# A change to a kernel

A Trainium2 kernel in raw Bass. Each change is traced through the code before it is run; then its result is given, and at the end why.

## The inputs

From the reference program:

~~~python
D_MODEL = 1024
BATCH = 1
SEQ = 256
DEPTH = 2
SSD_HEADS = 16
SSD_HEAD_DIM = 64
SSD_WIDTH = SSD_HEADS * SSD_HEAD_DIM
SSD_GROUPS = 4
SSD_STATE = 128
CONV_K = 4
SSD_CHUNK = 128
CONV_DIM = SSD_WIDTH + 2 * SSD_GROUPS * SSD_STATE
ATT_HEADS = 16
ATT_HEAD_DIM = 64
ATT_WIDTH = ATT_HEADS * ATT_HEAD_DIM
ATT_BRANCHES = ((128, 1), (512, 4), (2048, 16))
BAND_BLOCK = 128
MIX_WIDTH = SSD_WIDTH + ATT_WIDTH
IN_PROJ = SSD_WIDTH + CONV_DIM + SSD_HEADS + 3 * ATT_WIDTH
D_FF = 2816
EPS = 1e-6
DEPTH_2 = 1
CONV_DIM_2 = 512
CONV_WIDTH = 31
GLA_HEADS = 4
GLA_DK = 128
GLA_DV = 256
GLA_LOWRANK = 16
GLA_TAU = 16.0
GLA_CHUNK = 64
QK_DIM = GLA_HEADS * GLA_DK
V_DIM = GLA_HEADS * GLA_DV
N_BRANCH = 2
N_GROUPS = 4
EXPERTS_PER_GROUP = 8
N_EXPERTS = N_GROUPS * EXPERTS_PER_GROUP
TOP_K = 2
D_EXPERT = 512
N_MOD = 6
IN_SIZES = (2 * CONV_DIM_2, QK_DIM, QK_DIM, V_DIM, V_DIM, GLA_LOWRANK, N_BRANCH * D_MODEL)
_drawn_inputs = setup_inputs
def setup_inputs(seed=0):
    out = dict(first_inputs(seed))
    for name, value in second_inputs(seed + 1).items():
        if name != "x":
            out[name + "_2"] = value
    return out
def setup_inputs(seed=0):
    import zlib
    import numpy as np
    out = dict(_drawn_inputs(seed))
    spreads = {}
    factors = {'ffn1_norm': 3.5,
     'd_skip': 5.963,
     'ssd_norm': 3.205,
     'q_norm': 8.0,
     'k_norm': 8.0,
     'ffn2_norm': 5.293,
     'b_ada_2': 4.612,
     'g_norm1_2': 6.376,
     'b_dw_2': 64.0,
     'g_conv_ln_2': 64.0,
     'b_conv_ln_2': 200.0,
     'b_conv_pw_2': 157.92,
     'w_a2_2': 3.524,
     'b_a2_2': 34.582,
     'g_gla_norm_2': 8.0,
     'g_norm2_2': 5.044,
     'b_router_g_2': 22.965,
     'b_router_e_2': 80.078}
    for name, (base, spread) in spreads.items():
        noise = np.random.default_rng([zlib.crc32(name.encode()), seed]).standard_normal(out[name].shape)
        drawn = base * np.exp(spread * noise) if base else spread * noise
        out[name] = __import__('jax').numpy.asarray(drawn.astype(out[name].dtype))
    for name, factor in factors.items():
        out[name] = (out[name] * factor).astype(out[name].dtype)
    return out
~~~

## The kernel

This version passes the check below. Parts that the changes do not touch are left out, as marked.

~~~python
import itertools
from contextlib import ExitStack
import concourse.bass as bass
from concourse import mybir
import numpy as np
F32 = mybir.dt.float32
F32R = mybir.dt.float32r
U32 = mybir.dt.uint32
ALU = mybir.AluOpType
ACT = mybir.ActivationFunctionType
AX_X = mybir.AxisListType.X
P = 128
SEQ = 256
NT = SEQ // P
D = 1024
KD = D // P
DEPTH = 2
# ... lines 18 to 20 left out
HEADS = 16
# ... lines 22 to 25 left out
XBC = 2048
NX = XBC // P
# ... lines 28 to 47 left out
N_PROJ2 = 24
N_GROUPS = 4
PER_GROUP = 8
EXPERTS = N_GROUPS * PER_GROUP
D_EXPERT = 512
CPE = D_EXPERT // P
CAP = 64
LEVELS = (64, 32, 16, 8, 4, 2, 1)
PIECES = 8
SH1, SC1, GA1, SH2, SC2, GA2, SHF, SCF = range(PIECES)
B_ADA, B_C, B_N1, B_N2, B_NF, B_PW, B_GLA, B_DW, B_LG, B_LB, B_A2 = 0, 64, 72, 80, 88, 96, 104, 112, 116, 120, 124
N_COLC = CONV_W * NC2
K_ID, K_TRI, K_NEG, K_CNT, K_IOTA = 0, 128, 256, 640, 1024
N_CONST = 1088
def constants():
    t = np.arange(P)[:, None]
    out = [np.eye(P), (np.arange(P)[:, None] <= np.arange(P)[None, :])]
    cnts = []
    for tile, keys in ((0, P), (1, 2 * P)):
        d = t + tile * P - np.arange(keys)[None, :]
        cnts.append(sum(((d >= 0) & (d % r == 0) & (d // r <= BACK)).astype(np.float32) for r in DILATIONS))
    cnt = np.concatenate(cnts, 1)
    iota = np.broadcast_to(np.arange(CAP) + 1.0, (P, CAP))
    return np.ascontiguousarray(np.concatenate(out + [np.where(cnt > 0, 0.0, NEG), cnt, iota], 1).astype(np.float32))
def pair_masks():
    j, i = np.arange(P)[:, None], np.arange(P)[None, :]
    out = [(j // (2 * s) == i // (2 * s)) & (j % (2 * s) < s) & (i % (2 * s) >= s) for s in LEVELS] + [j == i]
    return np.ascontiguousarray(np.concatenate(out, 1).astype(np.float32))
class Order:
    def __init__(self, phases):
        self.first, n = {}, 0
        for name, uses in phases:
            self.first[name] = n
            n += uses
        self.total = n
    def __getitem__(self, name):
        return self.first[name]
def attention_fills():
    order = []
    for h in range(HEADS + 2):
        if h < HEADS:
            order.append(("S", h))
        if h >= 2:
# ... lines 91 to 98 stand in the diff
    fills = []
    slots, rows_d = [], []
    for l in range(DEPTH):
        fills += [(("norm", 3 * l), 4)] + [(("mod", 4 * l - 1), 1)] * l
        fills += [(("ffn", 2 * l), NF)] + [("params", 4)] * (not l)
        fills += [(("norm", 3 * l + 1), 4), (("mod", 4 * l), 1),
                  (("xbc", l), 8), (("dt", l), 1), (("z", l, 0), 1), (("xt", l), 4), (("bt", l), 1),
                  (("z", l, 1), 1), (("z", l, 2), 1), (("acum", l), 1), (("z", l, 3), 1), (("cb", l), 2)]
# ... lines 107 to 113 stand in the diff
    U1 = 3 * DEPTH
    A1 = 4 * DEPTH
    fills += [(("mod", 4 * DEPTH - 1), 1), (("norm", U1), 4), ("modt", 1), ("shift", 1), ("a1", 1), (("qk2", 0), 1), ("a2", 2)]
    fills += [(("qk2", j), 1) for j in range(1, 4)]
    for k in range(len(LEVELS) + 1):
        fills += [(("pc" if k < 4 else "v2", k % 4), 1), (("pairs", k), 2)]
    fills += [(("r", 0), 1), ("cross", 1), (("r", 1), 1), ("o", GH), (("r", 2), 1), (("r", 3), 1), ("osum", 2)]
    fills += [(("gates", j), 1) for j in range(4)] + [("mean", 1), (("gates", 4), 1), ("var", 1)]
    fills += [(("gates", j), 1) for j in range(5, 8)]
    fills += [(("pwa", 0), 1), (("pwb", 0), 1), (("pwa", 1), 1), (("pwb", 1), 1), ("ygla", 4), (("norm", U1 + 1), 4), ("router", 2),
              ("count", 1), ("moe", 7 + EXPERTS // 2 * 16)]
    slots += [("win2", N_PROJ2), ("pw", 2), ("glao", 4), ("wout2", 4), ("moe", EXPERTS * CPE)]
    rows_d += [("moe", EXPERTS * CPE)]
# ... lines 127 to 132 stand in the diff
            return ctx.enter_context(nc.sbuf_tensor(name, shape, dt))
        def sem(name):
            return ctx.enter_context(nc.semaphore(name))
        with nc.sbuf_tensor("ring", [P, SLOTS, SLOT], F32) as ring, \
                nc.sbuf_tensor("ring_d", [P, SLOTS, SLOT_D], F32) as ring_d, \
                nc.sbuf_tensor("arena", [P, ARENA], F32) as arena:
            pass
        A_V2, A_PC, A_RT, A_OSQ = 6144, 8192, 10240, 26368
        rings = SLOTS * SLOT + SLOTS * SLOT_D
        with nc.sbuf_tensor("pad_v2", [P, rings + A_V2], F32), nc.sbuf_tensor("in_v2", [P, KD, SEQ], F32R) as in_v2, \
                nc.sbuf_tensor("in_pc", [P, KD, SEQ], F32R) as in_pc, \
                nc.sbuf_tensor("in_rT", [P, KD, SEQ], F32R) as in_rT, \
                nc.sbuf_tensor("pad_osq", [P, A_OSQ - A_RT - KD * SEQ], F32), \
                nc.sbuf_tensor("u2l", [P, KD, SEQ], F32R) as u2l:
            pass
        ring_low = sb("ring_low", [P, SLOTS, SLOT], F32R)
        ring_d_low = sb("ring_d_low", [P, SLOTS, SLOT_D], F32R)
        low_at = [0]
        def beside(to):
            if to > low_at[0]:
                sb(f"pad{to}", [P, to - low_at[0]])
            low_at[0] = to
        def over(name, shape):
            low_at[0] += int(np.prod(shape))
            return sb(name, [P] + shape, F32R)
        A_HIGH = 2 * 2 * SEQ + NT * D
        A_HID = A_HIGH + NX * (SEQ + CONV_K - 1) + NX * SEQ + 3 * NT * D
        A_X = A_HIGH + NX * (SEQ + CONV_K - 1) + NX * SEQ + 4 * NT * D
        beside(2 * 2 * SEQ)
        ue = over("ue", [KD, 2, 2 * CAP])
        assert low_at[0] == A_HIGH
        high_b = over("high_b", [SLOTS, SLOT])
        high_r = over("high_r", [SLOTS, SLOT_D])
        A_OUT = low_at[0]
        beside(A_HID)
        hidh, hidl = over("hidh", [2, SEQ]), over("hidl", [2, SEQ])
        beside(A_X)
        xh, xl = over("xh", [KD, SEQ]), over("xl", [KD, SEQ])
        beside(ARENA)
        x = sb("x", [P, NT, D])
        x_rows = x[:, :, :]
        xnT = sb("xnT", [P, KD, SEQ])
        konst = sb("konst", [P, N_CONST])
        ones = sb("ones", [P, P])
        cola = sb("cola", [P, 2, N_COLA])
        heads3 = sb("heads3", [P, 3, DEPTH, HEADS])
        wdt = sb("wdt", [P, DEPTH, KD, HEADS])
# ... lines 180 to 185 left out
        mod = sb("mod", [P, PIECES, KD])
        gains = sb("gains", [P, 3, KD])
        cact = sb("cact", [P, KD])
        first = sb("first", [P, 2, KD])
        row_rstd = sb("row_rstd", [P, SEQ])
        N_PARAMS = 3 + 1 + DEPTH * 8 + 12 + 1 + 1 + 1 + 2 + 2
# ... lines 192 to 208 left out
        xraw = part([NX, SEQ + CONV_K - 1])
        after = at[0]
# ... lines 211 to 215 left out
        xc = part([NX, SEQ])
        after = at[0]
# ... lines 218 to 242 left out
        ada = part([D])
# ... lines 244 to 355 left out
        conv_done = sem("conv_done")
# ... lines 357 to 370 left out
        ysd_ready = sem("ysd_ready")
# ... lines 372 to 380 left out
        ada_used = sem("ada_used")
        pool_step = sem("pool_step")
# ... lines 383 to 454 left out
        SPLIT += [(RING["win", l] + 8 - X_SPLIT, 16 + X_SPLIT) for l in range(DEPTH)]
# ... lines 456 to 517 left out
        def _(sp):
# ... lines 519 to 529 left out
            def load_down(n0, i, j, down, row):
                claim_d(n0, i, j)
                s = (n0 + j) % SLOTS
                sp.dma_start(ring_d[:, s, :], down[bass.ds(row, P), :]).then_inc(loaded_d[s], LOAD)
# ... lines 534 to 562 left out
            for l in range(DEPTH):
# ... lines 564 to 614 left out
        def _(pe):
# ... lines 616 to 837 left out
                        mm = pe.matmul(b[:, gg * BLK:(gg + 1) * BLK], xc[:, 12 + g, P:SEQ], prev[:, g, :],
                                       start=True, stop=True)
                    mm.then_inc(filled, 1)
                project(l, FILL["v", l, 3], 15)
            def attention_and_out(l, a):
                m0 = FILL["att", l]
                n0 = RING["wout", l]
                def scores(h):
                    rows64 = slice(h % 2 * HD, h % 2 * HD + HD)
                    q, k = (turned_qk(part_, h // 2)[rows64, :] for part_ in range(2))
                    b = claim_bank(m0 + AF["S", h])
                    pe.matmul(b[:, 0:P], q[:, 0:P], k[:, 0:P], start=True, stop=True)
                    pe.matmul(b[:, P:3 * P], q[:, P:SEQ], k, start=True, stop=True).then_inc(filled, 1)
                def turn_weights(h):
                    pe.wait_ge(p_ready, HEADS * l + h + 1)
                    b = claim_bank(m0 + AF["T", h])
                    for c in range(3):
                        mm = pe.transpose(b[:, c * P:(c + 1) * P], sp3[:, h % 3, c * P:(c + 1) * P], ident)
                    mm.then_inc(filled, 1)
                def values(h):
                    pe.wait_ge(pt_ready, HEADS * l + h + 1)
                    b = bank_of(m0 + AF["T", h])
                    for t, c, key in ((0, 0, 0), (1, 1, 0), (1, 2, 1)):
                        mm = pe.matmul(b[:, 3 * P + t * HD:3 * P + (t + 1) * HD], pT[:, h % 2, c * P:(c + 1) * P],
                                       v[:, key, h * HD:(h + 1) * HD], start=(key == 0), stop=(key == t),
                                       skip_group_check=True)
                    mm.then_inc(av_done, 1)
                def turn_values(q):
                    for h in range(4 * q, 4 * q + 4):
                        wait_drained(pe, m0 + AF["T", h])
                    turn(m0 + AF["Y", q] - q, yatt, [q])
                def out_rows(k, halves=range(2)):
                    n = n0 + k // 2
                    if k >= KD:
                        wait_drained(pe, m0 + AF["Y", (k - KD) // 2])
                    wait_slot(n)
                    w = rows_part(n)
                    for c in halves:
                        for t in range(NT):
                            mm = pe.matmul(acc[:, t, c * 512:(c + 1) * 512], yT[:, k, t * P:(t + 1) * P],
                                           w[:, k % 2, c * 512:(c + 1) * 512], start=(k == 0), stop=(k == 15),
                                           skip_group_check=True)
                    return mm
# ... lines 881 to 887 stand in the diff
                    wait_drained(pe, FILL["qkt", l] + q)
                for h in range(HEADS + 3):
                    if h < HEADS:
                        scores(h)
                    if 2 <= h < HEADS + 2:
# ... lines 893 to 898 stand in the diff
                        pe.wait_ge(acc_free, a)
                        for q in range(4):
                            wait_drained(pe, FILL["yt", l] + q)
                    if h in UNITS:
                        mm = out_rows(UNITS[h])
                        if UNITS[h] % 2:
                            mm.then_inc(freed[(n0 + UNITS[h] // 2) % SLOTS], 1)
                turn_values(3)
                out_rows(14, [0])
                out_rows(15, [0]).then_inc(acc_half, 1)
                out_rows(14, [1])
                out_rows(15, [1]).then_inc(freed[(n0 + 7) % SLOTS], 1)
            def modulation(p):
                pe.wait_ge(ada_ready, p + 1)
                b = claim_bank(FILL["mod", p])
                for k in range(KD):
                    mm = pe.matmul(b[:, k:k + 1], ada[:, k * P:(k + 1) * P], ones[:, 0:1], start=True, stop=True)
                mm.then_inc(filled, 1)
            def w_in2():
                n0 = RING["win2"]
                b = claim_bank(FILL["a1"])
                for k in range(KD):
                    mm = pe.matmul(b[0:RANK, 0:SEQ], wa1[:, k, :], xnT[:, k, :], start=(k == 0), stop=(k == KD - 1))
                mm.then_inc(filled, 1)
                for j in range(4):
                    cols_split(FILL["qk2", j], j)
                    if j == 0:
                        wait_drained(pe, FILL["a1"])
                        for q in range(2):
                            b = claim_bank(FILL["a2"] + q)
                            for hh in range(2):
                                h = 2 * q + hh
                                mm = pe.matmul(b[:, hh * SEQ:(hh + 1) * SEQ], wa2[:, h * DK:(h + 1) * DK],
                                               a1T[0:RANK, :], start=True, stop=True)
                            mm.then_inc(filled, 1)
                for k in range(len(LEVELS) + 1):
                    if k < 4:
                        cols_split(FILL["pc", k], 4 + k)
                    else:
                        toks_out(FILL["v2", k - 4], n0 + 4 + k, 0, 0)
                    pairs(k)
                cols_split(FILL["r", 0], 12)
                cross()
                cols_split(FILL["r", 1], 13)
# ... lines 943 to 1026 left out
            def turned_columns():
                pe.wait_ge(gains_ready, 1)
                b = claim_bank(FILL["modt"])
                pe.transpose(b[0:PIECES * KD, 0:P], mod[:, :, :].rearrange("p a b -> p (a b)"), ident)
# ... lines 1031 to 1033 left out
                for k in range(KD):
                    mm = pe.matmul(b[:, 0:N_GROUPS + EXPERTS], mod[:, SH2, k:k + 1].to_broadcast([P, P]),
# ... lines 1036 to 1097 left out
            def gathered_experts():
# ... lines 1099 to 1156 left out
                g0 = 2 * DEPTH * NF
# ... lines 1158 to 1240 left out
            for l in range(DEPTH):
                turn_rows(3 * l)
                if l:
                    modulation(4 * l - 1)
# ... lines 1245 to 1248 left out
                modulation(4 * l)
# ... lines 1250 to 1252 left out
                modulation(4 * l + 2)
                ffn(2 * l + 1, 4 * l + 3, 3 * l + 2)
            modulation(4 * DEPTH - 1)
# ... lines 1256 to 1271 left out
        def _(pool):
            def load(p, k):
                w, col = (d["w_ada_2"][0], p * D) if p < 6 else (d["w_ada_f_2"], (p - 6) * D)
                pool.dma_start(w_ada[:, k % 2, :], w[k * P:(k + 1) * P, col:col + D]).then_inc(ada_in[k % 2], 16)
            def line(src):
                return src.rearrange("(k p) -> k p", p=P)
            for i, name in enumerate(("dt_bias", "a_log", "d_skip")):
                pool.dma_start(heads3[:, i, :, :], d[name].partition_broadcast(P)).then_inc(params_in, 16)
            pool.dma_start(wdt[:, :, :, :].rearrange("p l k h -> p (l k) h"),
                          d["w_in"][:, :, D + XBC:D + XBC + HEADS].rearrange("l (k p) h -> p (l k) h", p=P)).then_inc(params_in, 16)
            for l in range(DEPTH):
                for col, src in ((C_FFN1, line(d["ffn1_norm"][l])), (C_MIX, line(d["mix_norm"][l])),
                                 (C_FFN2, line(d["ffn2_norm"][l])),
                                 (C_CW, d["conv_w"][l].rearrange("k (c p) -> (k c) p", p=P)),
                                 (C_CB, line(d["conv_b"][l])), (C_SSD, line(d["ssd_norm"][l]))):
                    k = src.shape[0]
                    pool.dma_start(rows[col:col + k, l, :], src).then_inc(params_in, 16)
                for col, name in ((C_QN, "q_norm"), (C_KN, "k_norm")):
                    src = d[name][l:l + 1, :].unsqueeze(1).to_broadcast([1, 2, HD])
                    pool.dma_start(rows[col:col + 1, l, :].rearrange("a (b c) -> a b c", b=2), src).then_inc(params_in, 16)
            for col, src in ((B_ADA, d["b_ada_2"][0]), (B_ADA + 48, d["b_ada_f_2"]), (B_C, d["c_2"][0]),
                             (B_N1, d["g_norm1_2"][0]), (B_N2, d["g_norm2_2"][0]), (B_NF, d["g_final_2"]),
                             (B_PW, d["b_conv_pw_2"][0]), (B_GLA, d["g_gla_norm_2"][0]), (B_DW, d["b_dw_2"][0]),
                             (B_LG, d["g_conv_ln_2"][0]), (B_LB, d["b_conv_ln_2"][0]), (B_A2, d["b_a2_2"][0])):
                src = line(src)
                pool.dma_start(rows[col:col + src.shape[0], 2, :], src).then_inc(params_in, 16)
            pool.dma_start(rows[0:N_COLC, 3, :], d["w_dw_2"][0, :, 0, :].rearrange("k (c p) -> (k c) p", p=P))\
                .then_inc(params_in, 16)
            pool.dma_start(wa1[:, :, :], d["w_in_2"][0, :, A0:A0 + RANK].rearrange("(k p) r -> p k r", p=P))\
                .then_inc(params_in, 16)
            pool.dma_start(wa2[:, :], d["w_a2_2"][0]).then_inc(params_in, 16)
            for a, b, name in ((0, N_GROUPS, "g"), (N_GROUPS, N_GROUPS + EXPERTS, "e")):
                pool.dma_start(wr[:, :, a:b], d[f"w_router_{name}_2"][0].rearrange("(k p) r -> p k r", p=P))\
                    .then_inc(params_in, 16)
                pool.dma_start(br[:, a:b], d[f"b_router_{name}_2"][0].partition_broadcast(P)).then_inc(params_in, 16)
            pool.wait_ge(cact_ready, 1)
            load(0, 0)
            load(0, 1)
            for p in range(PIECES):
                for k in range(KD):
                    u = p * KD + k
                    pool.wait_ge(ada_in[k % 2], 16 * (u // 2 + 1))
                    row = w_ada[:, k % 2, :]
                    if k == 0:
# ... lines 1316 to 1328 stand in the diff
                pool.nop().then_inc(ada_ready, 1)
            pool.wait_ge(modt_ready, 1)
            pool.dma_start(rows_d2[0:PIECES * KD, :], modt[0:PIECES * KD, 0:P]).then_inc(rows_out, 16)
            pool.dma_start(rows_d2[PIECES * KD:, :], modt[0:3 * KD, P:2 * P]).then_inc(rows_out, 16)
            pool.wait_ge(rows_out, 32)
            pool.wait_ge(og_ready, 1)
            wait_slot_read(pool, RING["pw"] + 1)
            for i, (row, dst) in enumerate(((GA1, garow), (PIECES + 1, g1row), (SH2, shrow), (GA2, rowf[:, 0, :]),
                                            (PIECES + 2, rowf[:, 1, :]), (SHF, rowf[:, 2, :]))):
                pool.dma_start(dst, rows_d2[row * KD:(row + 1) * KD, :].rearrange("k p -> (k p)").partition_broadcast(P))\
                    .then_inc(rows_in if i else garow_in, 16)
            pool.wait_ge(rows_in, 5 * 16)
            pool.wait_ge(acc_free, A1 + 1)
            for t in range(NT):
                pool.tensor_tensor(token(t), by_part(x[:, t, :]), by_part(g1row), ALU.mult).then_inc(gained, 1)
                if t == 0:
                    pool.memset(selT, 0.0)
                    pool.memset(out_e, 0.0).then_inc(zeroed, 1)
        @block.scalar
        def _(act):
            n = [0]
            def step(ins):
                n[0] += 1
                ins.then_inc(act_step, 1)
                return n[0]
            for i, src in enumerate((d["ffn1_norm"][0], d["c_2"][0])):
                act.dma_start(first_rows[i * KD:(i + 1) * KD, :], src.rearrange("(k p) -> k p", p=P))\
                    .then_inc(first_in, 16)
            act.dma_start(konst[:, :], d["consts"]).then_inc(konst_in, 16)
            act.wait_ge(first_turned, 1)
            act.activation(first[:, :, :].rearrange("p a b -> p (a b)"), acc[:, 1, 512:512 + 2 * KD], ACT.Copy)\
                .then_inc(first_ready, 1)
            act.wait_ge(first_ready, 1)
            act.activation(cact[:, :], first[:, 1, :], ACT.Silu).then_inc(cact_ready, 1)
            def norm(u, gain, dst=xnT, shift=None):
                act.wait_ge(var_ready, u + 1)
                act.activation(std, ss, ACT.Sqrt).then_inc(std_ready, 1)
                if gain:
                    turned(FILL["norm", u], (0, 2), dst, 0, gain, shift)
            def rows_high(u, gain):
                for q in range(4):
                    wait_filled(act, FILL["norm", u] + q)
                    b = bank_of(FILL["norm", u] + q)
                    for kk in range(2):
# ... lines 1373 to 1390 left out
            def turned(m0, groups, dst, first, gain, shift=None):
                for q in groups:
                    wait_filled(act, m0 + q)
                    b = bank_of(m0 + q)
                    for kk in range(2):
                        k = 2 * q + kk
                        src = b[:, kk * SEQ:(kk + 1) * SEQ]
                        if shift:
                            ins = act.activation(dst[:, first + k, :], src, ACT.Identity, scale=gain(k), bias=shift(k))
                        else:
                            ins = act.mul(dst[:, first + k, :], src, gain(k))
# ... lines 1402 to 1430 left out
            def ssd_and_projections(l):
# ... lines 1432 to 1443 left out
                def conv_silu(q):
                    act.wait_ge(conv_done, NX * l + 4 * (q + 1))
# ... lines 1446 to 1504 left out
                for part_, col in ((0, C_QN), (1, C_KN)):
                    for q in range(4):
                        m = FILL["qkt", l] + 4 * part_ + q
# ... lines 1508 to 1513 left out
            def attention(l):
                m0 = FILL["att", l]
# ... lines 1516 to 1722 left out
            for l in range(DEPTH):
                for g in range(2 if l else 1):
                    high_block(RING["ffn", 2 * l], 0, g)
                rows_high(3 * l, lambda k: cola[:, l, C_FFN1 + k:C_FFN1 + k + 1] if l else first[:, 0, k:k + 1])
# ... lines 1727 to 1738 left out
                turned(FILL["yt", l], (0, 2), yT, 0, lambda k: cola[:, l, C_SSD + k:C_SSD + k + 1])
# ... lines 1740 to 1744 left out
            wait_summed(act, ROWD["ffn", 2 * DEPTH - 1], 0, NF - 1)
            act.dma_start(masks.rearrange("p a b -> p (a b)"), d["masks"]).then_inc(masks_in, 16)
            norm(U1, lambda k: gains[:, 0, k:k + 1], shift=lambda k: mod[:, SH1, k:k + 1])
# ... lines 1748 to 1783 left out
        def _(dve):
# ... lines 1785 to 1793 left out
            def turned(m0, groups, dst, first, gain, shift=None):
                for q in groups:
                    wait_filled(dve, m0 + q)
                    b = bank_of(m0 + q)
                    for kk in range(2):
                        k = 2 * q + kk
                        src = b[:, kk * SEQ:(kk + 1) * SEQ]
                        if shift:
                            ins = dve.tensor_scalar(dst[:, first + k, :], src, gain(k), shift(k), ALU.mult, ALU.add)
                        else:
                            ins = dve.tensor_scalar(dst[:, first + k, :], src, gain(k), None, ALU.mult)
# ... lines 1805 to 1859 left out
            def ffn(f, u):
# ... lines 1861 to 1881 left out
                if f % 2 and f < 2 * DEPTH - 1:
# ... lines 1883 to 1900 left out
            def ssd_and_projections(l):
# ... lines 1902 to 1909 left out
                def taps(ch):
                    return lambda k: cola[:, l, C_CW + k * NX + ch:C_CW + k * NX + ch + 1]
                for q in range(NX // 4):
# ... lines 1913 to 1941 left out
                    for k in range(CONV_K - 1):
                        for ch in chunks:
# ... lines 1944 to 1949 left out
                            else:
                                ins.then_inc(conv_done, 1)
# ... lines 1952 to 2027 left out
                    link(dve.tensor_tensor(sq, of, of, ALU.mult))
                    at_ = t * 32 + part_ * HEADS
                    link(dve.tensor_reduce(rq[:, at_:at_ + HEADS], heads_of(sq, HEADS), AX_X, ALU.add))
                for s in range(8):
                    decays(s)
                    low_w_block(7 + s)
                    mixes(s)
                    if s in (1, 2):
                        skips(s - 1)
                    if s in (5, 6):
                        squares(0, s - 5)
                for t in range(NT):
                    squares(1, t)
                dve.tensor_scalar(rq, rq, 1.0 / HD, EPS, ALU.mult, ALU.add).then_inc(sq_ready, 1)
                low_w_block(15)
                dve.wait_ge(std_ready2, 2 * l + 1)
                link(dve.reciprocal(rqr, rqs))
                for t in range(NT):
                    ins = dve.tensor_tensor(heads_of(qk[:, t, :], 32), heads_of(qk[:, t, :], 32),
                                            rqr[:, t * 32:(t + 1) * 32].unsqueeze(2).to_broadcast([P, 32, HD]),
                                            ALU.mult)
                ins.then_inc(qk_ready, 1)
                dve.wait_ge(y_done, 8 * (l + 1))
                for t in range(NT):
                    for c in range(2):
                        cs = slice(c * 512, (c + 1) * 512)
                        s = step(dve.tensor_tensor(xtok[:, t, cs], xtok[:, t, cs], acc[:, t, cs], ALU.add))
                after_step(s)
                dve.nop().then_inc(acc_free, 1)
                for q in range(2):
                    m = FILL["off", l] + q
                    wait_filled(dve, m)
                    o = xdt[:, 0, 0:512]
                    dve.tensor_tensor(heads_of(o, 8), heads_of(bank_of(m), 8),
                                      ex[:, HEADS + 8 * q:HEADS + 8 * q + 8].unsqueeze(2).to_broadcast([P, 8, HD]),
                                      ALU.mult).then_inc(drained[m % 4], 1)
                    wait_drained(dve, m)
                    cs = slice(q * 512, (q + 1) * 512)
                    link(dve.tensor_tensor(xtok[:, 1, cs], xtok[:, 1, cs], o, ALU.add))
                link(dve.tensor_tensor(flat, flat, z.rearrange("p t e -> p (t e)"), ALU.mult))
                link(dve.tensor_tensor(flat_dt, flat, flat, ALU.mult))
                link(dve.tensor_reduce(gs, heads_of(flat_dt, 8), AX_X, ALU.add))
                dve.tensor_scalar(gs, gs, 1.0 / BLK, EPS, ALU.mult, ALU.add).then_inc(sq_ready, 1)
                dve.wait_ge(std_ready2, 2 * l + 2)
# ... lines 2072 to 2078 stand in the diff
                    m = m0 + AF["S", h]
                    wait_filled(dve, m)
                    if h >= 3:
                        wait_filled(dve, m0 + AF["T", h - 3])
                    dve.tensor_tensor_reduce(sp3[:, h % 3, 0:P], bank_of(m)[:, 0:P], konst[:, K_NEG:K_NEG + P],
                                             1.0, NEG, ALU.add, ALU.max, mx[:, 2 * h:2 * h + 1])
                    dve.tensor_tensor_reduce(sp3[:, h % 3, P:3 * P], bank_of(m)[:, P:3 * P],
                                             konst[:, K_NEG + P:K_NEG + 3 * P],
                                             1.0, NEG, ALU.add, ALU.max, mx[:, 2 * h + 1:2 * h + 2])\
                        .then_inc(drained[m % 4], 1)
                    wait_drained(dve, m)
                    dve.tensor_scalar(nmx[:, 2 * h:2 * h + 2], mx[:, 2 * h:2 * h + 2], -(HD ** -0.5), None,
                                      ALU.mult).then_inc(smax_ready, 1)
                def weights(h):
                    dve.wait_ge(p_exp, HEADS * l + h + 1)
                    dve.tensor_tensor_reduce(sp3[:, h % 3, 0:P], sp3[:, h % 3, 0:P], konst[:, K_CNT:K_CNT + P],
                                             1.0, 0.0, ALU.mult, ALU.add, den[:, 2 * h:2 * h + 1])
                    dve.tensor_tensor_reduce(sp3[:, h % 3, P:3 * P], sp3[:, h % 3, P:3 * P],
                                             konst[:, K_CNT + P:K_CNT + 3 * P],
                                             1.0, 0.0, ALU.mult, ALU.add, den[:, 2 * h + 1:2 * h + 2])\
                        .then_inc(p_ready, 1)
                def attended(h):
                    dve.wait_ge(p_ready, HEADS * l + h + 1)
                    link(dve.reciprocal(rden[:, 2 * h:2 * h + 2], den[:, 2 * h:2 * h + 2]))
                    dve.wait_ge(av_done, HEADS * l + h + 1)
                    m = m0 + AF["T", h]
                    dve.tensor_tensor(yatt[:, :, h * HD:(h + 1) * HD],
                                      bank_of(m)[:, 3 * P:4 * P].rearrange("p (t e) -> p t e", t=NT),
                                      rden[:, 2 * h:2 * h + 2].unsqueeze(2).to_broadcast([P, NT, HD]), ALU.mult)\
                        .then_inc(drained[m % 4], 1)
                for h in range(HEADS + 3):
                    if h < HEADS:
                        maxima(h)
                    if 1 <= h <= HEADS:
# ... lines 2113 to 2118 stand in the diff
                dve.tensor_tensor(mod[:, p, :], bank_of(m)[:, 0:KD], colb[:, B_ADA + KD * p:B_ADA + KD * (p + 1)],
                                  ALU.add).then_inc(drained[m % 4], 1)
                wait_drained(dve, m)
            def low_of(b):
                n = RING["win2"] + W2_SPLIT[b]
                dve.wait_ge(w2_high, b + 1)
                dve.tensor_tensor(ring_low[:, n % SLOTS, :], ring[:, n % SLOTS, :],
                                  w2_high_home(b).rearrange("p k f -> p (k f)").bitcast(F32), ALU.subtract)\
                    .then_inc(w2_low, 1)
            def decays2():
                link(dve.memset(attn.rearrange("p a b -> p (a b)"), 0.0))
                link(dve.memset(lev_e[:, 1, 0:P], 1.0))
                link(dve.memset(zpad[:, :, 0:CONV_W - 1], 0.0))
                dve.wait_ge(u2_high, 1)
                dve.tensor_tensor(u2l[:, :, :], xnT[:, :, :], u2h.bitcast(F32), ALU.subtract)
                low_of(0)
                low_of(1)
                flat = graw.rearrange("p h s -> p (h s)")
                for q in range(2):
                    m = FILL["a2"] + q
                    wait_filled(dve, m)
                    for hh in range(2):
                        h = 2 * q + hh
                        ins = dve.tensor_scalar(graw[:, h, :], bank_of(m)[:, hh * SEQ:(hh + 1) * SEQ],
                                                colb[:, B_A2 + h:B_A2 + h + 1], None, ALU.add)
                    ins.then_inc(drained[m % 4], 1)
                for q in range(2):
                    wait_drained(dve, FILL["a2"] + q)
                dve.scalar_tensor_tensor(out=lev_e[:, 0, :], in0=flat, scalar=-1.0, in1=flat, op0=ALU.mult,
                                         op1=ALU.min).then_inc(gl_ready, 1)
                low_of(2)
                dve.wait_ge(gl_log, 1)
                link(dve.scalar_tensor_tensor(out=flat, in0=flat, scalar=0.0, in1=lev_e[:, 0, :],
                                              op0=ALU.min, op1=ALU.subtract))
                for h in range(GH):
                    for t in range(NT):
                        ts = slice(t * P, (t + 1) * P)
                        s = step(dve.tensor_tensor_scan(bcum[:, h, ts], lev_e[:, 1, 0:P], graw[:, h, ts], 0.0,
                                                        ALU.mult, ALU.add))
                after_step(s)
            def level(s, part_):
                e, o = lev_e[:, s % 2, :], lev_qk[:, s % 2, :]
                if s < len(LEVELS):
                    w = LEVELS[s]
# ... lines 2163 to 2169 left out
                    first, second = slice(0, w), slice(w, 2 * w)
                    width = 2 * w
                else:
# ... lines 2173 to 2178 left out
                    first, second = slice(0, P), slice(P, SEQ)
# ... lines 2180 to 2186 left out
                dve.tensor_tensor(ov[:, :, first], ev[:, :, first], kv[:, :, first], ALU.mult)
# ... lines 2188 to 2354 left out
            def routing():
                n36 = N_GROUPS + EXPERTS
                for t in range(NT):
                    m = FILL["router"] + t
                    wait_filled(dve, m)
                    dve.scalar_tensor_tensor(out=logit[:, t, :], in0=bank_of(m)[:, 0:n36], scalar=rstd[:, t:t + 1],
                                             in1=br[:, :], op0=ALU.mult, op1=ALU.add).then_inc(drained[m % 4], 1)
                for t in range(NT):
                    wait_drained(dve, FILL["router"] + t)
                lg, le = logit[:, :, 0:N_GROUPS], logit[:, :, N_GROUPS:]
                def first_max(score, width, top, mark):
                    link(dve.tensor_reduce(top, score, AX_X, ALU.max))
                    link(dve.tensor_tensor(mark, score, top.to_broadcast([P, NT, width]), ALU.is_equal))
                    link(dve.tensor_tensor(mark, mark, rank[:, 0:width].unsqueeze(1).to_broadcast([P, NT, width]),
                                           ALU.mult))
                    link(dve.tensor_reduce(rt_r, mark, AX_X, ALU.max))
                    link(dve.tensor_tensor(mark, mark, rt_r.to_broadcast([P, NT, width]), ALU.is_equal))
                first_max(lg, N_GROUPS, rt_mg, rt_og)
                link(dve.tensor_scalar(rt_pen, rt_og, -NEG, NEG, ALU.mult, ALU.add))
                for t in range(NT):
                    s = step(dve.tensor_tensor(
                        cand[:, t, :].rearrange("p (g e) -> p g e", g=N_GROUPS),
                        le[:, t, :].rearrange("p (g e) -> p g e", g=N_GROUPS),
                        rt_pen[:, t, :].unsqueeze(2).to_broadcast([P, N_GROUPS, PER_GROUP]), ALU.add))
                after_step(s)
                first_max(cand, EXPERTS, rt_m1, mark1)
                link(dve.scalar_tensor_tensor(out=cand, in0=mark1, scalar=2 * NEG, in1=cand,
                                              op0=ALU.mult, op1=ALU.add))
                first_max(cand, EXPERTS, rt_m2, mark2)
                dve.tensor_tensor(chosen, mark1, mark2, ALU.add).then_inc(mask_ready, 1)
                dve.tensor_tensor(rt_gd, lg, rt_mg.to_broadcast([P, NT, N_GROUPS]), ALU.subtract)
                dve.tensor_tensor(rt_pd, rt_m2, rt_m1, ALU.subtract).then_inc(rt_in, 1)
# ... lines 2387 to 2409 left out
            def gathered_experts():
                g0 = 2 * DEPTH * NF
# ... lines 2412 to 2513 left out
            def experts():
                m0, g0 = FILL["moe"] + 4, 2 * DEPTH * NF
# ... lines 2516 to 2563 left out
                for t in range(NT):
                    dve.wait_ge(std_ready, U1 + 3 + t)
                    link(dve.reciprocal(rstd[:, t:t + 1], std[:, t:t + 1]))
                    link(dve.scalar_tensor_tensor(out=xsc[:, t, :], in0=x[:, t, :], scalar=rstd[:, t:t + 1],
                                                  in1=rowf[:, 1, :], op0=ALU.mult, op1=ALU.mult))
                    dve.tensor_tensor(x[:, t, :], xsc[:, t, :], rowf[:, 2, :], ALU.add).then_inc(y_final, 1)
            dve.memset(ones[:, :], 1.0).then_inc(ones_set, 1)
            for l in range(DEPTH):
                if not l:
                    low_block(RING["ffn", 0], 0, 0)
                rows_low(3 * l, lambda k: cola[:, l, C_FFN1 + k:C_FFN1 + k + 1] if l else first[:, 0, k:k + 1])
                if l:
                    modulation(4 * l - 1)
                else:
                    low_block(RING["ffn", 0], 0, 1)
                ffn(2 * l, 3 * l)
                if not l:
                    for i in range(4):
                        wait_drained(dve, FILL["params"] + i)
                turned(FILL["norm", 3 * l + 1], (1, 3), xnT, 0, lambda k: cola[:, l, C_MIX + k:C_MIX + k + 1])
                modulation(4 * l)
                ssd_and_projections(l)
                turned(FILL["yt", l], (1, 3), yT, 0, lambda k: cola[:, l, C_SSD + k:C_SSD + k + 1])
                attention(l)
                for g in range(2):
                    low_block(RING["ffn", 2 * l + 1], 0, g)
                add_x(3 * l + 2, lambda t: 1.0, lambda: wait_slot_read(dve, RING["wout", l] + 7))
                rows_low(3 * l + 2, lambda k: cola[:, l, C_FFN2 + k:C_FFN2 + k + 1])
                modulation(4 * l + 2)
                ffn(2 * l + 1, 3 * l + 2)
            modulation(4 * DEPTH - 1)
            for i, (col, sc) in enumerate(((B_N1, SC1), (B_N2, SC2), (B_NF, SCF))):
                s = step(dve.scalar_tensor_tensor(out=gains[:, i, :], in0=mod[:, sc, :], scalar=1.0,
                                                  in1=colb[:, col:col + KD], op0=ALU.add, op1=ALU.mult))
            after_step(s)
            dve.nop().then_inc(gains_ready, 1)
            norm(U1, lambda k: gains[:, 0, k:k + 1], shift=lambda k: mod[:, SH1, k:k + 1])
            m = FILL["shift"]
            wait_filled(dve, m)
            dve.tensor_tensor(br[:, :], br[:, :], bank_of(m)[:, 0:N_GROUPS + EXPERTS], ALU.add)\
                .then_inc(drained[m % 4], 1)
            wait_drained(dve, m)
            decays2()
            branches()
# ... lines 2608 to 2615 stand in the diff
            few = dve.value_load(flag[0:1, 0:1], min_val=0, max_val=1)
            steps = n[0]
            with dve.If(few > 0):
                gathered_experts()
            n[0] = steps
            with dve.Else():
                experts()
            final()
_INS = ["x", "ffn1_norm", "ffn1_w_gate", "ffn1_w_up", "ffn1_w_down", "mix_norm", "w_in", "conv_w", "conv_b",
        "dt_bias", "a_log", "d_skip", "ssd_norm", "q_norm", "k_norm", "w_out", "ffn2_norm", "ffn2_w_gate",
        "ffn2_w_up", "ffn2_w_down", "c_2", "w_ada_2", "b_ada_2", "g_norm1_2", "w_in_2", "w_dw_2", "b_dw_2",
        "g_conv_ln_2", "b_conv_ln_2", "w_conv_pw_2", "b_conv_pw_2", "w_a2_2", "b_a2_2", "g_gla_norm_2",
        "w_gla_o_2", "w_out_2", "g_norm2_2", "w_router_g_2", "b_router_g_2", "w_router_e_2", "b_router_e_2",
        "w1_2", "w3_2", "w2_2", "w_ada_f_2", "b_ada_f_2", "g_final_2"]
_OUTS = [((1, 256, 1024), "float32")]
def kernel(**inputs):
    import numpy as _np
    import concourse.bacc as _bacc
    from concourse import mybir as _mybir
    from concourse.bass_utils import run_bass_kernel_spmd as _run
    nc = _bacc.Bacc("TRN2", target_bir_lowering=False, num_devices=1)
    arrays, args = {}, {}
    for name in _INS:
        a = _np.ascontiguousarray(inputs[name])
        arrays[f"in_{name}_dram"] = a
        args[name] = nc.dram_tensor(f"in_{name}_dram", a.shape, _mybir.dt.from_np(a.dtype), kind="ExternalInput").ap()
    for name, table in (("consts", constants()), ("masks", pair_masks())):
        arrays[f"in_{name}_dram"] = table
        args[name] = nc.dram_tensor(f"in_{name}_dram", table.shape, F32, kind="ExternalInput").ap()
    (shape, dtype), = _OUTS
    out = nc.dram_tensor("out_0_dram", shape, _mybir.dt.from_np(_np.dtype(dtype)), kind="ExternalOutput").ap()
    two_blocks(nc, args, out)
    r = _run(nc, [arrays], core_ids=[0])
    return r.results[0]["out_0_dram"]
~~~

## The check

Each version is built for the chip and then run in the instruction-level simulator with its race detector on. The run must end, and the outputs must be finite and agree with the reference within bounds. A version can fail by a data race, a semaphore race, a deadlock, NaN or inf, wrong values, a read of memory that it has not written, or a refusal by the build. The simulator fills memory that was never written with NaN and refuses most reads of bytes that still belong to an earlier tile. The race detector takes semaphore waits and drains, with what follows from them, as order. Queue order serves between TensorE's matmuls and transposes, except in the row-tile case below; on another engine it does not order a compute instruction's write after an earlier compute instruction's read, whatever the distance. It also counts as data races, when nothing orders them, two engines on one PSUM bank and 32-partition quadrant, reads included; two matmuls from different row tiles of one tiling mode into one bank and quadrant; and two Pool instructions in which different Q7 cores both read or both write the same 16 partitions, the cores being counted from each operand's start partition. A wait on an engine's compute instruction covers its earlier compute instructions. Most reads of SBUF or PSUM bytes last written under another tensor's name are refused, padding included.

## Change 1, to the kernel above

~~~diff
--- before.py
+++ after.py
@@ -91,8 +91,11 @@
             order.append(("T", h - 2))
         if h in TURNS:
             order.append(("Y", TURNS[h]))
+        if h == MOD_AT:
+            order.append("M")
     order.append(("Y", 3))
     return {step: i for i, step in enumerate(order)}
+MOD_AT = 10
 TURNS = {7: 0, 11: 1, 15: 2}
 UNITS = {0: 0, 1: 1, 2: 2, 3: 3, 4: 4, 7: 5, 8: 8, 9: 9, 11: 6, 12: 10, 13: 11, 15: 7, 16: 12, 18: 13}
 def two_blocks(nc, d, out):
@@ -107,7 +110,7 @@
         for j in range(8):
             fills += [(("qk", l, j), 1), (("bc", l, j), 1)]
         fills += [(("v", l, 0), 1), (("v", l, 1), 1), (("state", l), 2), (("v", l, 2), 1), (("off", l), 2),
-                  (("v", l, 3), 1), (("qkt", l), 8), (("mod", 4 * l + 1), 1), (("yt", l), 4), (("att", l), 2 * HEADS + 4),
+                  (("v", l, 3), 1), (("qkt", l), 8), (("yt", l), 4), (("att", l), 2 * HEADS + 5),
                   (("norm", 3 * l + 2), 4), (("mod", 4 * l + 2), 1), (("ffn", 2 * l + 1), NF)]
         slots += [(("ffn", 2 * l), NF), (("win", l), 24), (("wout", l), 8), (("ffn", 2 * l + 1), NF)]
         rows_d += [(("ffn", 2 * l), NF), (("ffn", 2 * l + 1), NF)]
@@ -127,6 +130,8 @@
     BLOCKS = ("xbc", "z", "qk", "v", "qk2", "v2", "pc", "r", "gates", "ygla", "pwb")
     FILL, RING, ROWD = Order(fills), Order(slots), Order(rows_d)
     AF = attention_fills()
+    for l in range(DEPTH):
+        FILL.first["mod", 4 * l + 1] = FILL["att", l] + AF["M"]
     ctx = ExitStack()
     with ctx:
         def sb(name, shape, dt=F32):
@@ -881,7 +886,6 @@
                 pe.wait_ge(qk_ready, l + 1)
                 turn(FILL["qkt", l], qk[:, :, 0:D], range(4))
                 turn(FILL["qkt", l] + 4, qk[:, :, D:2 * D], range(4))
-                modulation(4 * l + 1)
                 pe.wait_ge(ysd_ready, l + 1)
                 turn(FILL["yt", l], xtok, range(4))
                 for q in range(8):
@@ -893,6 +897,8 @@
                         turn_weights(h - 2)
                     if h in TURNS:
                         turn_values(TURNS[h])
+                    if h == MOD_AT:
+                        modulation(4 * l + 1)
                     if h >= 3:
                         values(h - 3)
                     if h == 0:
@@ -1316,13 +1322,12 @@
                         if p:
                             pool.wait_ge(filled, fill_count(FILL["mod", p - 1]))
                         if p % 4 == 1:
-                            pool.wait_ge(conv_done, NX * (p // 4 + 1))
+                            pool.wait_ge(ysd_ready, p // 4 + 1)
                         pool.tensor_scalar(ada, row, cact[:, 0:1], None, ALU.mult).then_inc(ada_used, 1)
                         pool.wait_ge(ada_used, u + 1)
                     else:
-                        pool.tensor_scalar(row, row, cact[:, k:k + 1], None, ALU.mult).then_inc(pool_step, 1)
-                        pool.wait_ge(pool_step, p * (KD - 1) + k)
-                        pool.tensor_tensor(ada, ada, row, ALU.add).then_inc(ada_used, 1)
+                        pool.scalar_tensor_tensor(out=ada, in0=row, scalar=cact[:, k:k + 1], in1=ada, op0=ALU.mult,
+                                                  op1=ALU.add).then_inc(ada_used, 1)
                         pool.wait_ge(ada_used, u + 1)
                     if u + 2 < PIECES * KD:
                         load((u + 2) // KD, (u + 2) % KD)
@@ -2072,7 +2077,6 @@
                 link(dve.reciprocal(gsr, gss))
                 dve.tensor_tensor(heads_of(flat, 8), heads_of(flat, 8), gsr.unsqueeze(2).to_broadcast([P, 8, BLK]),
                                   ALU.mult).then_inc(ysd_ready, 1)
-                modulation(4 * l + 1)
             def attention(l):
                 m0 = FILL["att", l]
                 def maxima(h):
@@ -2113,6 +2117,8 @@
                         weights(h - 1)
                     if h >= 3:
                         attended(h - 3)
+                    if h == MOD_AT:
+                        modulation(4 * l + 1)
             def modulation(p):
                 m = FILL["mod", p]
                 wait_filled(dve, m)
@@ -2608,8 +2614,8 @@
             merge()
             rms(U1 + 1)
             dve.wait_ge(rows_in, 5 * 16)
+            routing()
             token_rows(0)
-            routing()
             token_rows(1)
             placing()
             dve.wait_ge(flag_ready, 1)
~~~

### Trace

1. The diff, hunk by hunk.
 - `attention_fills`: a step "M" is appended at `h == MOD_AT`, with `MOD_AT = 10`.
 - `fills`: `("mod", 4l+1)` is removed before `yt`, and `att` grows from `2*HEADS+4` to `2*HEADS+5`.
 - `FILL.first["mod", 4l+1]` becomes `FILL["att", l] + AF["M"]`.
 - TensorE: `modulation(4l+1)` moves from before `yt` into the attention loop at h = 10, between `turn_values` and `values(h - 3)`.
 - Pool: the wait at p % 4 == 1 changes from `conv_done` to `ysd_ready`. A multiply and an add become one `scalar_tensor_tensor` into `ada`, and `pool_step` goes away.
 - VectorE: `modulation(4l+1)` moves from the end of the SSD part to the end of attention iteration 10.
 - VectorE: `routing()` moves before `token_rows(0)`.

2. Does the count of fills hold? The list holds S for 16 heads, T for 16, Y four times and M once, which makes 37. That equals 2*16 + 5. `MOD_AT` is a module name defined before `two_blocks` is called, so the lookup works.

3. Does the TensorE claim order equal the list order? The list appends S(h), T(h-2), Y and then M. TensorE runs `scores(h)`, `turn_weights(h - 2)`, `turn_values` and `modulation`. h = 10 is not in `TURNS = {7: 0, 11: 1, 15: 2}`, so iteration 10 is S10, T8, M in both, and the numbers agree.

4. Fill numbers relative to `m0`:
 - h=0: S0=0. h=1: S1=1. h=2: S2=2, T0=3. h=3: S3=4, T1=5. h=4: 6, 7. h=5: 8, 9. h=6: S6=10, T4=11.
 - h=7: S7=12, T5=13, Y0=14. h=8: S8=15, T6=16. h=9: S9=17, T7=18.
 - h=10: S10=19, T8=20, M=21.
 - h=11: S11=22, T9=23, Y1=24.
 - h=12: S12=25, T10=26. h=13: 27, 28. h=14: S14=29, T12=30. h=15: S15=31, T13=32, Y2=33. h=16: T14=34. h=17: T15=35. Last: Y3=36.

5. The bank rotation is four deep: drains go to `drained[m % 4]`, and bank users are `bank_of(m)`. The body of `claim_bank` is left out. Its use before each fresh fill, against the plain `bank_of` in `values`, with four drain semaphores, shows that a claim of fill m waits for fill m-4 to be drained.

6. Who drains a T fill? `values(h)` writes columns 3P to 4P of `bank_of(m0 + AF["T", h])` and raises `av_done`. `attended(h)` waits `av_done >= HEADS*l + h + 1`, reads those columns and then does `.then_inc(drained[m % 4], 1)` with `m = m0 + AF["T", h]`. So T(h) is drained only after `values(h)`, which TensorE issues in iteration h + 3. `turn_values` leans on the same meaning, since it waits for T(4q) to T(4q+3) as the sign that `yatt` is written.

7. Claims around the new step:
 - S10=19 needs 15=S8, drained by `maxima(8)`. T8=20 needs 16=T6; `values(6)` ran in iteration 9, so it closes.
 - M=21 needs 17=S9, drained by `maxima(9)` in VectorE iteration 9. It closes.
 - After M, `values(7)` runs in iteration 10.
 - S11=22 needs 18=T7, which `attended(7)` drains after `values(7)`. It closes.
 - T9=23 needs 19=S10, drained by `maxima(10)`. It closes.
 - Y1=24 needs 20=T8. T8 needs `attended(8)`, which needs `av_done` from `values(8)`.

8. Where is `values(8)` issued? In iteration h = 11 the TensorE code does `if h in TURNS: turn_values(TURNS[h])`, then `if h == MOD_AT:`, then `if h >= 3: values(h - 3)`. So `values(8)` stands behind `turn_values(1)` on the same queue. `turn(m0 + AF["Y", q] - q, yatt, [q])` with q = 1 fills number 24, whose bank holds T8. TensorE waits for T8's drain before it reaches the instruction that allows that drain. VectorE sits in `attended(8)` at `dve.wait_ge(av_done, HEADS * l + 9)`. Neither can move.

9. Does the arithmetic also condemn the version before? There M is absent: S11=21, T9=22, Y1=23, which needs 19=S10, drained by `maxima(10)` without any later TensorE work. Y0=14 needs 10=S6 and Y2=32 needs 28=S14. All three Y claims fell on S banks. In the new numbering Y0 needs S6 and Y2=33 needs 29=S14; only Y1 now falls on a T bank, because M stands between T8 and Y1. The cycle is therefore new.

10. Could a different drainer of T8 break the cycle? The ScalarE attention body is left out and presumably copies transposed weights to `pT`, raising `pt_ready`. The printed increment in `attended` is the bank's release for fill T, and `values` reuses that bank after the copy, so an earlier release would let Y1 fill the bank and `values(8)` then write over it. The printed `turn_values` wait requires the later meaning.

11. Pool's gate: at p = 1 and p = 5 it now waits `ysd_ready` 1 and 2. VectorE raises that once per layer, after its conv taps, so the increment covers the `conv_done` increments printed on VectorE. The new wait asks for nothing TensorE delays behind M. At p = 2 it waits for `filled` of mod 1, which is now M. That is later but reachable in iteration 10.

12. Pool's fused instruction: `in0=row`, a [P,1] pointer scalar in `cact`, `in1=ada`, `out=ada`, all SBUF and written earlier. Each is followed by `pool.wait_ge(ada_used, u + 1)`, so the next read of `ada` and the reload of `row` are ordered. Whether Pool takes this instruction the Trainium skill does not say; the printed waits show no race.

13. `routing()` before `token_rows(0)`: `routing` reads `bank_of` the router fills and `br`, and waits for `filled` itself. The body of `token_rows` is left out; nothing printed links the two.

14. Weighing: the cycle of step 8 arises in layer 0, head iteration 11, on every schedule, since TensorE's queue order is fixed. It comes before the routing change and does not depend on timing. The only competitor that could be met earlier is a refusal of Pool's fused instruction, for which no printed line speaks. The forecast is that the kernel stops with TensorE waiting for T8's bank and VectorE waiting for `av_done`.

Verdict before the run: it deadlocks (chance of passing: 4 in 100).

### Result

The version was refused by the build.

~~~text
ValueError: I-8402: Engine Pool is invalid for TensorScalarPtr instruction. Must be DVE. A scalar_tensor_tensor runs only on the Vector engine (DVE), and the compiler refuses the program. Use nc.vector.scalar_tensor_tensor
  line 2653, in kernel: two_blocks(nc, args, out)
  line 1277, in two_blocks: @block.gpsimd
  line 1329, in _: pool.scalar_tensor_tensor(out=ada, in0=row, scalar=cact[:, k:k + 1], in1=ada, op0=ALU.mult,
~~~

## Trying a fix

The build refuses `pool.scalar_tensor_tensor` at line 1329: I-8402 says that this instruction runs only on the Vector engine. The change set it off by fusing Pool's multiply and add. Work on Pool has to go back to `tensor_scalar`, a `pool_step` wait and `tensor_tensor`, with the count `p * (KD - 1) + k`; VectorE would need new ordering. No other printed Pool line uses the instruction. The refusal hid the cycle of step 8: Y1=24 claims the bank of T8=20, whose drain needs `values(8)` behind it. M must stand at least two iterations from every turn at 7, 11 and 15. `MOD_AT = 9` gives S10=20, T8=21, S11=22, T9=23, Y1=24, so Y1 needs only S10. 12 and 14 would close a cycle again.

~~~diff
--- before.py
+++ after.py
@@ -96,5 +96,5 @@
     order.append(("Y", 3))
     return {step: i for i, step in enumerate(order)}
-MOD_AT = 10
+MOD_AT = 9
 TURNS = {7: 0, 11: 1, 15: 2}
 UNITS = {0: 0, 1: 1, 2: 2, 3: 3, 4: 4, 7: 5, 8: 8, 9: 9, 11: 6, 12: 10, 13: 11, 15: 7, 16: 12, 18: 13}
@@ -1327,6 +1327,7 @@
                         pool.wait_ge(ada_used, u + 1)
                     else:
-                        pool.scalar_tensor_tensor(out=ada, in0=row, scalar=cact[:, k:k + 1], in1=ada, op0=ALU.mult,
-                                                  op1=ALU.add).then_inc(ada_used, 1)
+                        pool.tensor_scalar(row, row, cact[:, k:k + 1], None, ALU.mult).then_inc(pool_step, 1)
+                        pool.wait_ge(pool_step, p * (KD - 1) + k)
+                        pool.tensor_tensor(ada, ada, row, ALU.add).then_inc(ada_used, 1)
                         pool.wait_ge(ada_used, u + 1)
                     if u + 2 < PIECES * KD:
~~~

Pool again issues only instructions that the base version built, and the wait orders the add after the multiply. With M=19 after S9=17 and T7=18, M needs S8=15, S10 needs T6=16 and S11 needs T7, whose `values` are already issued; T9=23 needs M, drained in VectorE iteration 9. The total stays 37. What remains is the moved `routing()`, whose scratch and the body of `token_rows` are left out, and the later Pool gate. Chance of passing: 77 in 100.

The patched version passed the check.

The run confirms that the restored Pool pair builds and that the whole kernel passes with `MOD_AT = 9`; it was not run on a chip. The refusal is cured, at the price of the fused instruction. The cycle at `MOD_AT = 10` and the `routing()` move were never run alone. The counts of the cycle also rest on `claim_bank`, whose body is left out: that a claim of fill m waits for the drain of fill m-4 is read from its use. "M must stand at least two iterations from every turn" is false: at h = 16, one after turn 15, M would claim S15's bank, drained by `maxima(15)`.

## Why change 1 failed

The deciding rule comes from the message: Pool has no `scalar_tensor_tensor`, and the compiler refuses the program. The refused call is made while the program is being built, so neither event order nor data plays a part.

Before the change, the product and the sum were two Pool instructions of accepted forms, with a wait on `pool_step` between them. No program exists for the refused version, so nothing reaches a chip.

The trace in hindsight. Step 12 went wrong. It checked memories and waits of the fused instruction but left open "Whether Pool takes this instruction", and step 14 then set a refusal aside because "no printed line speaks" for it. A refusal precedes any run, so legality on the engine had to be weighed first. The printed code hints at it: every other printed `scalar_tensor_tensor` is called on `dve`, while Pool's printed compute calls are `tensor_scalar`, `tensor_tensor` and `memset`. That is a sign; the rule itself comes from the message.

Step 9 is also inexact. There are four Y claims, and Y3 falls on T13's bank in both numberings (35 on 31 before, 36 on 32 after). It is harmless, since `values(13)` is issued at h = 16, before `turn_values(3)`.

The cycle of step 8 was not run, because the refusal came first. Its arithmetic recounts from the printed lines, and the patched version does not have it: its Y1 falls on S10's bank.

To carry over. When a change puts a new form of instruction on an engine, by fusing two or by moving one, check first that the engine accepts it. `scalar_tensor_tensor` runs only on the Vector engine, and on Pool it is refused at build time, before any ordering or bank fault in the same change can show.
